# Layer with delta-rule and retention mixing followed by a gated feed-forward network

A Trainium2 kernel in Tile, and a series of changes to it. Each change is traced through the code, then its result is given.

The kernel streams 128-row weight blocks through two `wraw` buffers, splits each into a high and a low float32r part on act and vec, and multiplies with the three products of `mm3` on the tensor engine. Generators spawned on a build-time clock (`Order`) interleave the elementwise work of the delta-rule heads, the retention heads and the feed-forward part with these products; the order in which they emit instructions is the order on the tensor, act, vec and pool queues. PSUM results come from one pool of eight one-bank tiles under the tag `ps`, and most SBUF intermediates come from 64 slots under the tag `s`. In the delta-rule branch `solve` inverts the 32-by-32 diagonal blocks on vec through a DRAM relayout, and `solve_up` joins them into 128-by-128 inverses with small matmuls before `scan` runs the four chunks of each head. Tile's semaphores order writers and readers of each tile across engines, and flags such as `hd["got"]` make a generator emit a reader only after its writer.

## The inputs

The reference program's inputs, by name, type and shape:

~~~text
x: float32 [1, 512, 1024]
g_mix: float32 [1, 1024]
w_in: float32 [1, 1024, 9232]
ret_norm_g: float32 [1, 1024]
dn_conv_w: float32 [1, 4, 3072]
dn_a_log: float32 [1, 8]
dn_dt_bias: float32 [1, 8]
dn_norm_g: float32 [1, 128]
w_ret_br: float32 [1, 1024, 1024]
w_dn_br: float32 [1, 1024, 1024]
w_o: float32 [1, 1024, 1024]
g_ffn: float32 [1, 1024]
w_up: float32 [1, 1024, 5632]
ffn_conv_w: float32 [1, 3, 5632]
ffn_conv_b: float32 [1, 5632]
w_down: float32 [1, 2816, 1024]
g_final: float32 [1024]
~~~

## The kernel

This version passes the check below.

~~~python
import heapq
import math
from contextlib import ExitStack
import numpy as np
import concourse.bacc as bacc
import concourse.bass as bass
import concourse.tile as tile
from concourse import bass_utils, mybir
F32 = mybir.dt.float32
F32R = mybir.dt.float32r
AF = mybir.ActivationFunctionType
ALU = mybir.AluOpType
PSUM = bass.MemoryType.PSUM
DRAM = bass.MemoryType.DRAM
P = 128
T = 512
D = 1024
NT = T // P
KT = D // P
H = 8
RDK = 64
DFF = 2816
NF = DFF // P
EPS = 1e-6
GN_EPS = 1e-5
DK_SCALE = 128 ** -0.5
RQ, RK, RV, RG, DQ, DK_, DV_, DZ, DB, GR, GD = (
    0, 512, 1024, 2048, 3072, 4096, 5120, 6144, 7168, 7184, 8208)
P_CW, P_RG, P_DG, P_FW, P_FB, P_BA, P_GM, P_GF, P_N = 0, 96, 104, 105, 237, 281, 409, 417, 425
C_ID, C_U, C_QD, C_VD, C_GC, C_RC, C_RS, C_N = 0, 128, 256, 768, 776, 780, 1036, 1292
def weight_blocks():
    b = []
    for g in range(2):
        for h in range(4 * g, 4 * g + 4):
            b += [("c", "w_in", o + h * P) for o in (DK_, DQ, DV_)]
        if g == 0:
            for o in (RQ, RK, RV, RV + 512):
                b += [("r", "w_in", 2 * i, o) for i in range(4)]
    b += [("c", "w_in", RG + c * P) for c in range(8)]
    b += [("c", "w_in", DZ + c * P) for c in range(8)]
    for c in range(8):
        b += [("c", "w_in", GD + c * P), ("c", "w_in", GR + c * P),
              ("c", "w_dn_br", c * P), ("c", "w_ret_br", c * P)]
    for o in (0, 512):
        b += [("r", "w_o", 2 * i, o) for i in range(4)]
    for j in range(NF):
        b += [("c", "w_up", j * P), ("c", "w_up", DFF + j * P)]
    for o in (0, 512):
        b += [("r", "w_down", 2 * i, o) for i in range(NF // 2)]
    return b
BLOCKS = weight_blocks()
class Order:
    HOP = 0.2
    def __init__(self):
        self.clock = 0.0
        self.free = {}
        self.tasks = []
        self.n = 0
        self.now = None
        self.done = None
    def issue(self, engine, us):
        at = self.clock if self.now is None else self.now
        self.done = self.free[engine] = max(self.free.get(engine, 0.0), at) + us
    def product(self, us):
        self.clock += us
        self.done = self.clock
    def spawn(self, gen, after=0.0):
        self.n += 1
        heapq.heappush(self.tasks, ((self.clock if self.now is None else self.now) + after, self.n, gen))
    def poll(self):
        while self.tasks and self.tasks[0][0] <= self.clock:
            at, _, gen = heapq.heappop(self.tasks)
            self.now, self.done = at, None
            try:
                more = next(gen) or 0.0
                at = (at if self.done is None else self.done + self.HOP) + more
                self.n += 1
                heapq.heappush(self.tasks, (at, self.n, gen))
            except StopIteration:
                pass
            self.now = None
    def hold(self, cond):
        while not cond():
            self.clock = max(self.clock, self.tasks[0][0])
            self.poll()
TABLES = (AF.Exp, AF.Silu, AF.Sigmoid)
class Engine:
    def __init__(self, order, name, engine, cost):
        self.order, self.name, self.engine, self.cost = order, name, engine, cost
        self.table = None
    def __getattr__(self, op):
        f = getattr(self.engine, op)
        def call(out, *args, **kw):
            n = math.prod((args[0] if op == "bn_stats" else out).shape[1:])
            us = self.cost(n) + (0.09 if "accum_out" in kw else 0.0)
            if len(args) > 1 and args[1] in TABLES and args[1] != self.table:
                self.table = args[1]
                us += 1.3
            self.order.issue(self.name, us)
            return f(out, *args, **kw)
        return call
class Products:
    def __init__(self, order, engine):
        self.order, self.engine = order, engine
    def matmul(self, out, lhsT, rhs, start, stop):
        m = max(lhsT.shape[-1], out.shape[-1])
        if lhsT.dtype == F32R:
            self.order.product(max(256, out.shape[-1]) / 2400)
        else:
            self.order.product(max(2 * m, 4 * out.shape[-1], 64) / 2400)
        self.engine.matmul(out, lhsT, rhs, start=start, stop=stop)
    def transpose(self, out, in_, identity):
        self.order.product(0.108)
        self.engine.transpose(out, in_, identity)
def body(nc, tc, ctx, io):
    sp = nc.sync
    order = Order()
    spawn, poll, hold = order.spawn, order.poll, order.hold
    vec = Engine(order, "vec", nc.vector, lambda n: 0.08 + 0.00104 * n)
    act = Engine(order, "act", nc.scalar, lambda n: 0.12 + 0.00085 * n)
    pool = Engine(order, "pool", nc.gpsimd, lambda n: 0.3 + 0.001 * n)
    pe = Products(order, nc.tensor)
    const = ctx.enter_context(tc.tile_pool(name="const", bufs=1))
    heap = ctx.enter_context(tc.tile_pool(name="heap", bufs=1))
    wp = ctx.enter_context(tc.tile_pool(name="wp", bufs=1))
    mini = ctx.enter_context(tc.tile_pool(name="mini", bufs=1))
    psp = ctx.enter_context(tc.tile_pool(name="psp", bufs=8, space=PSUM))
    dram = ctx.enter_context(tc.tile_pool(name="dram", bufs=1, space=DRAM))
    mix = ExitStack()
    small = mix.enter_context(tc.tile_pool(name="small", bufs=1))
    late = []
    HEAP, HEAP2, RAWB, WB = 64, 20, 2, 4
    def S(name, dt=F32):
        return heap.tile([P, T], dt, name=name, tag="s", bufs=HEAP)
    def S2(name, dt=F32):
        return late[0].tile([P, T], dt, name=name, tag="s2", bufs=HEAP2)
    def s4(name, n=4, bufs=16):
        return mini.tile([P, n], F32, name=name, tag=f"n{n}", bufs=bufs)
    def PS(name):
        return psp.tile([P, T], F32, name=name, tag="ps")
    def v3(ap, n=4):
        return ap.rearrange("p (n f) -> p n f", n=n)
    def bc(ap, f=P):
        return ap.unsqueeze(2).to_broadcast([ap.shape[0], ap.shape[1], f])
    def ck(n, f=P):
        return slice(n * f, (n + 1) * f)
    PW = 0.6
    raws, ready = {}, {}
    count = dict(fetch=0, split=0, take=0)
    def fetch():
        i = count["fetch"]
        if i < len(BLOCKS):
            raws[i] = wp.tile([P, D], F32, name="wraw", tag="wraw", bufs=RAWB)
            sp.dma_start(raws[i], io["w"][i])
            count["fetch"] += 1
    def weights():
        i = count["split"]
        if i == len(BLOCKS):
            return
        count["split"] += 1
        while i not in raws:
            yield 0.3
        raw = raws.pop(i)
        hi = wp.tile([P, D], F32R, name="whi", tag="whi", bufs=WB)
        act.copy(hi, raw)
        yield
        lo = wp.tile([P, D], F32R, name="wlo", tag="wlo", bufs=WB)
        vec.tensor_tensor(lo, raw, hi.bitcast(F32), ALU.subtract)
        ready[i] = (hi, lo)
        yield
        fetch()
    def take(kind):
        i = count["take"]
        count["take"] += 1
        assert BLOCKS[i][0] == kind
        hold(lambda: i in ready)
        hi, lo = ready.pop(i)
        n = 8 if kind == "c" else 2
        return v3(hi, n), v3(lo, n)
    def used():
        spawn(weights(), 0.1)
    def mm3(ps, whi, wlo, xhi, xlo, start, stop):
        pe.matmul(ps, whi, xhi, start=start, stop=False)
        pe.matmul(ps, whi, xlo, start=False, stop=False)
        pe.matmul(ps, wlo, xhi, start=False, stop=stop)
    def dense_c(x, name):
        whi, wlo = take("c")
        ps = PS(name)
        for k in range(KT):
            mm3(ps, whi[:, k], wlo[:, k], x[0][k], x[1][k], k == 0, k == KT - 1)
            poll()
        used()
        return ps
    def dense_c_halves(x, names, ready_half, first=None):
        ws, pss = [], [PS(n) for n in names]
        for hf in range(2):
            c = ck(hf, 256)
            for k in range(KT if first else 0):
                hold(lambda: ready_half(hf, k))
                first(hf, k)
                poll()
            for i, ps in enumerate(pss):
                if hf == 0:
                    ws.append(take("c"))
                for k in range(KT):
                    hold(lambda: ready_half(hf, k))
                    mm3(ps[:, c], ws[i][0][:, k], ws[i][1][:, k], x[0][k][:, c], x[1][k][:, c], k == 0, k == KT - 1)
                    poll()
                if hf:
                    used()
        return pss
    def dense_r(pss, x, k0=0, nb=4, last=KT, done=None, groups=(range(NT),), tail=1):
        blocks = {}
        def block(i, ts):
            if i not in blocks:
                blocks[i] = take("r")
            whi, wlo = blocks[i]
            hold(lambda: x[1][k0 + 2 * i + 1] is not None)
            for t in ts:
                for kk in range(2):
                    k = k0 + 2 * i + kk
                    mm3(pss[t], x[0][k][:, ck(t)], x[1][k][:, ck(t)], whi[:, kk], wlo[:, kk],
                        k == 0, k == last - 1)
                    poll()
        for ts in groups:
            for i in range(nb - tail):
                block(i, ts)
                if ts is groups[-1]:
                    used()
            for t in ts:
                for i in range(nb - tail, nb):
                    block(i, (t,))
                    if t == NT - 1:
                        used()
                spawn(done(t))
    cst = const.tile([P, 256], F32, name="cst")
    cst2 = small.tile([P, C_N - 256], F32, name="cst2")
    prm = const.tile([P, P_N], F32, name="prm")
    ident = cst[:, C_ID:C_ID + P]
    umask = cst[:, C_U:C_U + P]
    ones = const.tile([P, P], F32, name="ones")
    vec.memset(ones, 1.0)
    mhalf = const.tile([P, 4], F32, name="mhalf")
    vec.memset(mhalf, -0.5)
    def rsqrt(out, ms):
        pool.tensor_tensor(out, ms, mhalf[:, :out.shape[1]], ALU.pow)
    def load_rows(src, n, S=S):
        g = [S(f"{n}{i}") for i in range(2)]
        for i in range(2):
            sp.dma_start(g[i], src[ck(i, T)].partition_broadcast(P))
        return g
    def row_scale(ssq, out):
        r = s4("rs", 1)
        vec.scalar_tensor_tensor(r, ssq[:, :1], EPS, ssq[:, 1:], ALU.add, ALU.add)
        yield
        rsqrt(out, r)
    def half_ssq(ssq, i, half, junk):
        if i == 0:
            act.activation(junk, half, AF.Square, scale=1.0 / 32.0, accum_out=ssq[:, i:i + 1])
        else:
            vec.scalar_tensor_tensor(junk, half, 1.0 / 1024.0, half, ALU.mult, ALU.mult, accum_out=ssq[:, i:i + 1])
    def split(dst_hi, dst_lo, src, scale=None):
        if scale is None:
            act.copy(dst_hi, src)
            yield
            vec.tensor_tensor(dst_lo, src, dst_hi.bitcast(F32), ALU.subtract)
        else:
            act.activation(dst_hi, src, AF.Identity, scale=scale)
            yield
            vec.scalar_tensor_tensor(dst_lo, src, scale, dst_hi.bitcast(F32), ALU.mult, ALU.subtract)
    def transpose4(src, name):
        pt = PS(name)
        for n in range(NT):
            pe.transpose(pt[:, ck(n)], src[:, ck(n)], ident)
        return pt
    xv = io["x"].rearrange("(t p) d -> t p d", p=P)
    x_in = [[S(f"x{t}{i}") for i in range(2)] for t in range(NT)]
    alog = const.tile([P, H], F32, name="alog")
    dtb = const.tile([P, H], F32, name="dtb")
    for t in range(NT):
        for i in range(2):
            sp.dma_start(x_in[t][i], xv[t, :, ck(i, T)])
        if t == 0:
            sp.dma_start(cst, io["cst"][:, :256])
        if t == 1:
            sp.dma_start(prm, io["prm"])
    for i in range(RAWB):
        fetch()
    sp.dma_start(alog, io["dn_a_log"].partition_broadcast(P))
    sp.dma_start(dtb, io["dn_dt_bias"].partition_broadcast(P))
    sp.dma_start(cst2, io["cst"][:, 256:])
    xs_all = [None] * NT
    warm = PS("warm")
    for _ in range(16):
        pe.matmul(warm[:, :P], ones, ones, start=True, stop=True)
    order.clock = 0.0
    def norm_in(t):
        xs = [S(f"xs{t}{i}") for i in range(2)]
        ssq = s4("ssqx", 2)
        for i in range(2):
            half_ssq(ssq, i, x_in[t][i], xs[i])
        yield
        rr = s4("rr", 1)
        yield from row_scale(ssq, rr)
        yield
        vec.tensor_scalar(xs[0], x_in[t][0], rr, None, ALU.mult)
        if t < 2:
            act.activation(xs[1], x_in[t][1], AF.Identity, scale=rr)
        else:
            pool.tensor_scalar(xs[1], x_in[t][1], rr, None, ALU.mult)
        xs_all[t] = xs
    for t in range(NT):
        spawn(norm_in(t), (3.4, 4.9, 6.5, 8.0)[t])
    ba_hi = const.tile([P, 8 * 16], F32R, name="ba_hi")
    ba_lo = const.tile([P, 8 * 16], F32R, name="ba_lo")
    spawn(split(ba_hi, ba_lo, prm[:, P_BA:P_BA + P]), 5.5)
    ba_hi, ba_lo = v3(ba_hi, 8), v3(ba_lo, 8)
    for i in range(WB):
        spawn(weights(), (9.5, 11.0, 13.0, 15.0)[i])
    uhi = [S(f"uhi{k}", F32R) for k in range(KT)]
    ulo = [S(f"ulo{k}", F32R) for k in range(KT)]
    u = (uhi, ulo)
    u_ready = set()
    def u_split(hf, k, pt):
        yield from split(uhi[k][:, ck(hf, 256)], ulo[k][:, ck(hf, 256)], pt, prm[:, P_GM + k:P_GM + k + 1])
        u_ready.add((hf, k))
    def u_half(hf):
        while not (xs_all[2 * hf] and xs_all[2 * hf + 1]):
            yield 0.1
        yield 0.5
        for k2 in range(KT // 2):
            pt = PS("pt")
            for kk in range(2):
                k = 2 * k2 + kk
                for t in range(2):
                    pe.transpose(pt[:, ck(2 * kk + t)], xs_all[2 * hf + t][k // 4][:, ck(k % 4)], ident)
            for kk in range(2):
                spawn(u_split(hf, 2 * k2 + kk, pt[:, ck(kk, 256)]), 0.1)
            yield -0.2
    for hf in range(2):
        spawn(u_half(hf), 4.0 + 4.0 * hf)
    def t48(name):
        return const.tile([P, NT, H], F32, name=name)
    def hn(name):
        return const.tile([P, H, NT], F32, name=name)
    def flat(a):
        return a.rearrange("p h n -> p (h n)")
    beta, G, nG, eG, egl, ekd = (hn(n) for n in ("beta", "G", "nG", "eG", "egl", "ekd"))
    g_dram = dram.tile([32, P], F32, name="g_dram")
    e_dram = dram.tile([32, P], F32, name="e_dram")
    have = set()
    def decays(pba):
        ba_c = const.tile([16, T], F32, name="ba_c")
        act.copy(ba_c, pba[:16])
        yield
        pbt = PS("pbt")
        for t in range(NT):
            pe.transpose(pbt[:, ck(t, 16)], ba_c[:, ck(t)], ident[:16, :16])
        ba = const.tile([P, NT, 16], F32, name="ba")
        e = const.tile([P, NT, 16], F32, name="e")
        ea = const.tile([P, H], F32, name="ea")
        yield
        act.activation(ea, alog, AF.Exp)
        vec.tensor_copy(ba, pbt[:, :64].rearrange("p (t c) -> p t c", c=16))
        vec.tensor_tensor(ba[:, :, 8:], ba[:, :, 8:], dtb.unsqueeze(1).to_broadcast([P, NT, H]), ALU.add)
        vec.scalar_tensor_tensor(e, ba, -1.0, ba, ALU.mult, ALU.min)
        yield
        act.activation(e, e, AF.Exp)
        yield
        z, z2, pl = t48("z"), t48("z2"), t48("pl")
        ec = e[:, :, 8:]
        vec.tensor_scalar(z, ec, 2.0, None, ALU.add)
        vec.reciprocal(z, z)
        vec.tensor_tensor(z, z, ec, ALU.mult)
        vec.tensor_tensor(z2, z, z, ALU.mult)
        vec.tensor_scalar(pl, z2, 2.0 / 17.0, 2.0 / 15.0, ALU.mult, ALU.add)
        for m in (13, 11, 9, 7, 5, 3, 1):
            vec.tensor_tensor(pl, pl, z2, ALU.mult)
            vec.tensor_scalar(pl, pl, 2.0 / m, None, ALU.add)
        vec.tensor_tensor(pl, pl, z, ALU.mult)
        vec.scalar_tensor_tensor(pl, ba[:, :, 8:], 0.0, pl, ALU.max, ALU.add)
        gneg = hn("gneg")
        vec.scalar_tensor_tensor(gneg.rearrange("p h n -> p n h"), pl, -1.0,
                                 ea.unsqueeze(1).to_broadcast([P, NT, H]), ALU.mult, ALU.mult)
        num, den = t48("num"), t48("den")
        vec.scalar_tensor_tensor(num, ba[:, :, :8], 0.0, e[:, :, :8], ALU.is_ge, ALU.max)
        vec.tensor_scalar(den, e[:, :, :8], 1.0, None, ALU.add)
        vec.reciprocal(den, den)
        vec.tensor_tensor(beta.rearrange("p h n -> p n h"), num, den, ALU.mult)
        yield 1.0
        pg = PS("pg")
        pe.matmul(pg[:, :32], umask, flat(gneg), start=True, stop=True)
        pe.matmul(pg[:, 32:64], ones, flat(gneg), start=True, stop=True)
        yield
        gl = hn("gl")
        vec.tensor_copy(flat(G), pg[:, :32])
        vec.tensor_copy(flat(gl), pg[:, 32:64])
        vec.tensor_scalar(nG, G, -1.0, None, ALU.mult)
        vec.tensor_tensor(ekd, gl, G, ALU.subtract)
        yield
        act.activation(eG, G, AF.Exp)
        act.activation(egl, gl, AF.Exp)
        act.activation(ekd, ekd, AF.Exp)
        yield
        pgt = PS("pgt")
        pe.transpose(pgt[:32, :P], flat(G), ident)
        pe.transpose(pgt[:32, P:2 * P], flat(eG), ident)
        yield
        gt = const.tile([32, 2 * P], F32, name="gt")
        vec.tensor_copy(gt, pgt[:32, :2 * P])
        sp.dma_start(g_dram, gt[:, :P])
        sp.dma_start(e_dram, gt[:, P:])
        have.add("G")
    em, egb = {}, {}
    def row_of(d, h):
        return d[4 * h:4 * h + 4, :].rearrange("n f -> (n f)").partition_broadcast(P)
    def decay_tiles(hs):
        while "G" not in have:
            yield 0.3
        for h in hs:
            spawn(decay_tile(h))
            yield 0.7
    def decay_tile(h):
        gb = S(f"gb{h}")
        sp.dma_start(gb, row_of(g_dram, h))
        yield 5.0 if h < GH else 2.6
        for n in range(NT):
            act.activation(gb[:, ck(n)], gb[:, ck(n)], AF.Abs, bias=nG[:, h, n:n + 1])
        act.activation(gb, gb, AF.Exp, scale=-1.0)
        yield
        em[h] = gb
    def conv_silu(ps, ci, name):
        w = prm[:, P_CW + 4 * ci:P_CW + 4 * ci + 4]
        acc = S(name)
        act.activation(acc, ps, AF.Identity, scale=w[:, 3:4])
        yield
        for j in (2, 1, 0):
            s = 3 - j
            vec.scalar_tensor_tensor(acc[:, s:], ps[:, :T - s], w[:, j:j + 1], acc[:, s:], ALU.mult, ALU.add)
        yield
        act.activation(acc, acc, AF.Silu)
        yield
        return acc
    GH = 4
    NS = GH * NT
    NP = 4 * NS
    tts = [small.tile([P, NT, P], F32, name=f"tt{i}") for i in range(GH)]
    tas = [small.tile([P, NT, 64], F32, name=f"ta{i}") for i in range(2)]
    def clear():
        for tl in tts + tas:
            pool.memset(tl, 0.0)
            yield 3.0
    spawn(clear(), 30.0)
    a_dram = [dram.tile([4, GH, NT, 32, 32], F32, name=f"a_dram{g}") for g in range(2)]
    x_dram = [dram.tile([4, GH, NT, 32, 32], F32, name=f"x_dram{g}") for g in range(2)]
    R32 = [ck(b, 32) for b in range(4)]
    heads = [dict(h=h, got=set()) for h in range(H)]
    def k_front(hd, ps):
        h = hd["h"]
        kT = hd["kT"] = yield from conv_silu(ps, 8 + h, f"k{h}")
        yield PW
        pkt = transpose4(kT, "pkt")
        pkk = PS("pkk")
        for n in range(NT):
            pe.matmul(pkk[:, ck(n)], kT[:, ck(n)], kT[:, ck(n)], start=True, stop=True)
        yield -0.8
        A = hd["A"] = S(f"A{h}")
        ktok = hd["ktok"] = S(f"ktok{h}")
        ssk = s4("ssk")
        for n in range(NT):
            act.activation(A[:, ck(n)], pkt[:, ck(n)], AF.Square, accum_out=ssk[:, n:n + 1])
        while "G" not in have:
            yield 0.3
        for n in range(NT):
            act.activation(ktok[:, ck(n)], pkt[:, ck(n)], AF.Identity, scale=ekd[:, h, n:n + 1])
        yield -0.9
        vec.tensor_scalar(ssk, ssk, EPS, None, ALU.add)
        rk = s4("rk")
        yield
        rsqrt(rk, ssk)
        yield
        while h not in em:
            yield 0.3
        c1, c2, s = (mini.tile([P, 4], F32, name=n, tag=n, bufs=10) for n in ("c1", "c2", "sr"))
        vec.tensor_tensor(c1, beta[:, h], rk, ALU.mult)
        vec.tensor_tensor(s, c1, rk, ALU.mult)
        vec.scalar_tensor_tensor(c2, s, -1.0, eG[:, h], ALU.mult, ALU.mult)
        for n in range(NT):
            vec.scalar_tensor_tensor(A[:, ck(n)], pkk[:, ck(n)], s[:, n:n + 1], em[h][:, ck(n)], ALU.mult, ALU.mult)
        yield
        pool.affine_select(v3(em[h]), v3(em[h]), [[0, NT], [1, P]], ALU.is_ge, 0.0, base=0, channel_multiplier=-1)
        hd["c1"], hd["c2"] = c1, c2
        yield
        for b in range(4):
            sp.dma_start(a_dram[h // GH][b, h % GH].rearrange("n i j -> i n j"), v3(A)[R32[b], :, R32[b]])
        hd["got"].add("k")
    def q_front(hd, ps):
        h = hd["h"]
        qT = hd["qT"] = yield from conv_silu(ps, h, f"q{h}")
        yield PW
        pqt = transpose4(qT, "pqt")
        yield
        ssq = s4("ssqq")
        junk = S("junk")
        for n in range(NT):
            act.activation(junk[:, ck(n)], pqt[:, ck(n)], AF.Square, accum_out=ssq[:, n:n + 1])
        yield
        vec.tensor_scalar(ssq, ssq, EPS, None, ALU.add)
        rq = s4("rq")
        yield
        rsqrt(rq, ssq)
        yield
        rqs = hd["rqs"] = mini.tile([P, 4], F32, name="rqs", tag="rqs", bufs=10)
        vec.tensor_scalar(rqs, rq, DK_SCALE, None, ALU.mult)
        while "k" not in hd["got"]:
            yield 0.3
        gb = S(f"egb{h}")
        sp.dma_start(gb, row_of(e_dram, h))
        pqk = PS("pqk")
        for n in range(NT):
            pe.matmul(pqk[:, ck(n)], hd["kT"][:, ck(n)], qT[:, ck(n)], start=True, stop=True)
        yield
        hd["attn"] = em.pop(h)
        vec.tensor_tensor(hd["attn"], pqk, hd["attn"], ALU.mult)
        yield 1.5
        vec.tensor_tensor(qT, qT, gb, ALU.mult)
        hd["got"].add("q")
    def v_front(hd, ps):
        vT = yield from conv_silu(ps, 16 + hd["h"], f"v{hd['h']}")
        while "k" not in hd["got"]:
            yield 0.3
        yield PW
        pvt = transpose4(vT, "pvt")
        yield
        hd["vtok"] = S(f"vtok{hd['h']}")
        for n in range(NT):
            act.activation(hd["vtok"][:, ck(n)], pvt[:, ck(n)], AF.Identity, scale=hd["c1"][:, n:n + 1])
        hd["got"].add("v")
    def solve(g):
        group = heads[g * GH:(g + 1) * GH]
        while not all("k" in hd["got"] for hd in group):
            yield 0.3
        while g > 0 and not all("o" in hd["got"] for hd in heads[(g - 1) * GH:g * GH]):
            yield 0.3
        sa = [heap.tile([P, 32, 16], F32, name=f"sa{i}", tag="s", bufs=HEAP) for i in range(2)]
        adv = a_dram[g].rearrange("b h n i j -> (b h n) i j")
        for i in range(2):
            sp.dma_start(sa[i][:NP], adv[:, :, ck(i, 16)])
        xx = small.tile([P, 32, 32], F32, name="xx", tag="xx", bufs=1)
        tmp = small.tile([P, 32, 32], F32, name="xtmp", tag="xtmp", bufs=1)
        pool.memset(xx[:NP], 0.0)
        pool.memset(xx.rearrange("p a b -> p (a b)")[:NP, ::33], 1.0)
        yield 6.0
        for j in range(31):
            shp = [NP, j + 1, 31 - j]
            a = sa[j // 16][:NP, j + 1:, j % 16].unsqueeze(1).to_broadcast(shp)
            tv, xv_ = tmp[:NP, :j + 1, j + 1:], xx[:NP, :j + 1, j + 1:]
            vec.tensor_tensor(tv, a, xx[:NP, :j + 1, j:j + 1].to_broadcast(shp), ALU.mult)
            vec.tensor_tensor(xv_, xv_, tv, ALU.subtract)
            yield
        sp.dma_start(x_dram[g].rearrange("b h n i j -> (b h n) (i j)"), xx[:NP].rearrange("p a b -> p (a b)"))
        for i, hd in enumerate(group):
            for b in range(4):
                sp.dma_start(tts[i][R32[b], :, R32[b]], x_dram[g][b, i].rearrange("n j i -> j n i"))
        yield 6.5
        for i, hd in enumerate(group):
            spawn(solve_up(hd, i), i * 5.0)
    def solve_up(hd, i):
        tt, ta, A = tts[i], tas[i % 2], v3(hd["A"])
        R = R32
        while i >= 2 and "up" not in heads[hd["h"] - 2]["got"]:
            yield 0.3
        for b, c in ((0, 0), (1, 1), (2, 0)):
            vec.transpose(ta[R[b], :, ck(c, 32)], tt[R[b], :, R[b]])
        pm, pn = PS("pm0"), PS("pn0")
        for n in range(NT):
            c = ck(n, 32)
            pe.matmul(pm[:32, c], A[R[1], n, R[0]], tt[R[1], n, R[1]], start=True, stop=True)
            pe.matmul(pn[:32, c], A[R[3], n, R[2]], tt[R[3], n, R[3]], start=True, stop=True)
        yield
        m1 = S("m1")
        vec.tensor_scalar(m1[R[0], :128], pm[:32, :128], -1.0, None, ALU.mult)
        vec.tensor_scalar(m1[R[2], :128], pn[:32, :128], -1.0, None, ALU.mult)
        yield PW
        pm, pn = PS("pm1"), PS("pn1")
        for n in range(NT):
            c = ck(n, 32)
            pe.matmul(pm[:32, c], ta[R[0], n, :32], m1[R[0], c], start=True, stop=True)
            pe.matmul(pn[:32, c], ta[R[2], n, :32], m1[R[2], c], start=True, stop=True)
            pe.matmul(pm[:32, ck(8 + n, 32)], m1[R[0], c], ta[R[0], n, :32], start=True, stop=True)
        yield
        act.copy(tt[R[0], :, R[1]], v3(pm[:32, :128]))
        act.copy(tt[R[2], :, R[3]], v3(pn[:32, :128]))
        act.copy(ta[R[1], :, :32], v3(pm[:32, 256:384]))
        yield 0.3
        pm = PS("pm2")
        for n in range(NT):
            pe.matmul(pm[:64, ck(n, 64)], A[64:, n, :64], tt[64:, n, 64:], start=True, stop=True)
        yield
        vec.tensor_scalar(m1[:64, 128:384], pm[:64, :256], -1.0, None, ALU.mult)
        yield 0.3
        pm = PS("pm3")
        for n in range(NT):
            pe.matmul(pm[:64, ck(n, 64)], ta[:64, n], m1[:64, 128 + n * 64:192 + n * 64], start=True, stop=True)
        yield
        act.copy(tt[:64, :, 64:], v3(pm[:64, :256]))
        hd["got"].add("up")
        while not {"q", "v"} <= hd["got"]:
            yield 0.3
        yield 0.3
        yield from scan(hd, i)
    doT = {}
    def scan(hd, i):
        h = hd["h"]
        o = S(f"o{h}")
        ssqo = s4("ssqo")
        st = None
        for n in range(NT):
            c = ck(n)
            ps = v3(PS("psc"))
            R = hd["vtok"][:, c]
            if n > 0:
                pe.matmul(ps[:, 0], hd["kT"][:, c], st, start=True, stop=True)
                yield
                R = small.tile([P, P], F32, name="R", tag="R", bufs=5)
                vec.scalar_tensor_tensor(R, ps[:, 0], hd["c2"][:, n:n + 1], hd["vtok"][:, c], ALU.mult, ALU.add)
                yield
            pe.matmul(ps[:, 1], tts[i][:, n], R, start=True, stop=True)
            yield
            vn = small.tile([P, P], F32, name="vn", tag="vn", bufs=5)
            act.copy(vn, ps[:, 1])
            yield
            if n < NT - 1:
                pe.matmul(ps[:, 3], hd["ktok"][:, c], vn, start=True, stop=True)
            if n > 0:
                pe.matmul(ps[:, 2], hd["qT"][:, c], st, start=True, stop=False)
            pe.matmul(ps[:, 2], hd["attn"][:, c], vn, start=(n == 0), stop=True)
            yield
            if n < NT - 1:
                sn = small.tile([P, P], F32, name="Sn", tag="Sn", bufs=8)
                if n == 0:
                    vec.tensor_copy(sn, ps[:, 3])
                else:
                    vec.scalar_tensor_tensor(sn, st, egl[:, h, n:n + 1], ps[:, 3], ALU.mult, ALU.add)
                st = sn
            act.activation(o[:, c], ps[:, 2], AF.Identity, scale=hd["rqs"][:, n:n + 1])
            spawn(scan_ssq(o[:, c], ssqo[:, n:n + 1]), 0.4)
            yield
        yield 0.8
        ms = s4("mso")
        vec.tensor_scalar(ms, ssqo, 1.0 / P, EPS, ALU.mult, ALU.add)
        r = s4("ro")
        yield
        rsqrt(r, ms)
        yield
        vec.tensor_tensor(v3(o), v3(o), bc(r), ALU.mult)
        hd["got"].add("o")
        yield PW
        pt = transpose4(o, "pot")
        yield
        d = S(f"doT{h}")
        act.activation(d, pt, AF.Identity, scale=prm[:, P_DG:P_DG + 1])
        doT[h] = d
    def scan_ssq(o, ssq):
        junk = small.tile([P, P], F32, name="junk", tag="junk", bufs=2)
        act.activation(junk, o, AF.Square, accum_out=ssq)
        yield
    rc = cst2[:, C_RC - 256:C_RC].rearrange("p (t c) -> p t c", t=NT)
    rs = cst2[:, C_RS - 256:C_RS].rearrange("p (t c) -> p t c", t=NT)
    qdec = cst2[:, C_QD - 256:C_QD - 256 + T]
    vdec = cst2[:, C_VD - 256:C_VD - 248]
    gch = cst2[:, C_GC - 256:C_GC - 252]
    rqT, rkT, krot = [None] * NT, [None] * NT, [None] * NT
    rv = [[None, None] for _ in range(NT)]
    def rotary(ps, t, name):
        def hv(a):
            return a.rearrange("p (h c) -> p h c", c=64)
        x, y = S(name), S("roty")
        v, yv = hv(ps), hv(y)
        vec.tensor_tensor(hv(x), v, rc[:, t].unsqueeze(1).to_broadcast([P, 8, 64]), ALU.mult)
        vec.tensor_tensor(yv[:, :, :32], v[:, :, 32:], rs[:, t, :32].unsqueeze(1).to_broadcast([P, 8, 32]), ALU.mult)
        vec.tensor_tensor(yv[:, :, 32:], v[:, :, :32], rs[:, t, 32:].unsqueeze(1).to_broadcast([P, 8, 32]), ALU.mult)
        vec.tensor_tensor(x, x, y, ALU.add)
        return x
    def rq_front(pss):
        def done(t):
            x = rotary(pss[t], t, "qrot")
            yield PW
            pt = transpose4(x, "prqT")
            yield
            q = S(f"rqT{t}")
            vec.tensor_tensor(q, pt, qdec, ALU.mult)
            rqT[t] = v3(q)
        return done
    def rk_front(pss):
        def done(t):
            x = rotary(pss[t], t, f"krot{t}")
            yield PW
            pt = transpose4(x, "prkT")
            yield
            k = S(f"rkT{t}")
            act.copy(k, pt)
            rkT[t], krot[t] = v3(k), v3(x)
        return done
    def rv_front(c):
        def of(pss):
            def done(t):
                v = S(f"rv{t}{c}")
                vec.tensor_tensor(v3(v), v3(pss[t]), bc(vdec[:, 4 * c:4 * c + 4]), ALU.mult)
                rv[t][c] = v
                yield
            return done
        return of
    roT = {}
    states = {}
    def ret_scores(h):
        hp, e = divmod(h, 2)
        r = ck(e, 64)
        ps = PS("prs")
        for n in range(NT):
            pe.matmul(ps[:, ck(n)], rkT[n][r, hp], rqT[n][r, hp], start=True, stop=True)
        yield
        sT = S("sT")
        vec.tensor_tensor(v3(sT), v3(ps), umask.unsqueeze(1).to_broadcast([P, NT, P]), ALU.mult)
        return sT
    def ret_state(hp):
        sts = states[hp] = [None]
        for n in range(NT - 1):
            vv = rv[n][hp // 2][:, slice((2 * hp % 4) * P, (2 * hp % 4 + 2) * P)]
            pk = PS("pkv")
            pe.matmul(pk[:, :256], krot[n][:, hp], vv, start=True, stop=True)
            yield
            st = small.tile([P, P], F32, name="rS", tag="rS", bufs=7)
            for e in range(2):
                r = ck(e, 64)
                if n == 0:
                    vec.tensor_copy(st[r], pk[r, ck(e)])
                else:
                    vec.tensor_tensor(st[r], pk[r, ck(e)], sts[n][r], ALU.add)
            yield
            act.activation(st, st, AF.Identity, scale=gch[:, hp:hp + 1])
            sts.append(st)
            yield
    def ret_out(h, sT):
        hp, e = divmod(h, 2)
        r = ck(e, 64)
        po = PS("pro")
        st6 = small.tile([P, NT, 6], F32, name="st6", tag="st6", bufs=4)
        mv = small.tile([P, NT, 2], F32, name="mv", tag="mv", bufs=4)
        for n in range(NT):
            vv = rv[n][hp // 2][:, ck(h % 4)]
            pe.matmul(po[:, ck(n)], sT[:, ck(n)], vv, start=True, stop=(n == 0))
            if n > 0:
                pe.matmul(po[:, ck(n)], rqT[n][r, hp], states[hp][n][r], start=False, stop=True)
        yield
        for n in range(NT):
            vec.bn_stats(st6[:, n], po[:, ck(n)])
        for n in range(NT):
            vec.bn_aggr(mv[:, n], st6[:, n])
        rr, var = s4("rgn"), s4("rvar")
        vec.tensor_scalar(var, mv[:, :, 1], GN_EPS, None, ALU.add)
        yield
        rsqrt(rr, var)
        yield
        ro = S("ro")
        for n in range(NT):
            vec.tensor_scalar(ro[:, ck(n)], po[:, ck(n)], mv[:, n, 0:1], rr[:, n:n + 1], ALU.subtract, ALU.mult)
        yield PW
        pt = transpose4(ro, "proT")
        yield
        d = S(f"roT{h}")
        act.activation(d, pt, AF.Identity, scale=prm[:, P_RG + h:P_RG + h + 1])
        roT[h] = d
    def ret_back():
        while any(a is None for a in (*rqT, *rkT, *(b for a in rv for b in a))):
            yield 0.3
        for hp in range(4):
            sTs = []
            for h in (2 * hp, 2 * hp + 1):
                sTs.append((yield from ret_scores(h)))
            yield from ret_state(hp)
            for h in (2 * hp, 2 * hp + 1):
                spawn(ret_out(h, sTs[h % 2]))
                yield 2.0
            yield 1.0
    pba = PS("pba")
    def ba_part(hf, k):
        c = ck(hf, 256)
        mm3(pba[:16, c], ba_hi[:, k], ba_lo[:, k], uhi[k][:, c], ulo[k][:, c], k == 0, k == KT - 1)
        if hf and k == KT - 1:
            spawn(decays(pba), 0.2)
    spawn(decay_tiles(range(GH)))
    def dn_front(g):
        for hd in heads[g * GH:(g + 1) * GH]:
            fronts = (k_front, q_front, v_front)
            names = ("pk", "pq", "pv")
            if hd["h"] == 0:
                pss = dense_c_halves(u, names[:2], lambda hf, k: (hf, k) in u_ready, ba_part)
                for f, ps in zip(fronts, pss):
                    spawn(f(hd, ps))
                fronts, names = fronts[2:], names[2:]
            for f, n in zip(fronts, names):
                spawn(f(hd, dense_c(u, n)))
        spawn(solve(g))
    dn_front(0)
    for front in (rq_front, rk_front, rv_front(0), rv_front(1)):
        if front is rk_front:
            spawn(decay_tiles(range(GH, H)), 45.0)
        pss = [PS("pr") for _ in range(NT)]
        dense_r(pss, u, done=front(pss))
    spawn(ret_back())
    dn_front(1)
    dd, rr_ = ([None] * 8, [None] * 8), ([None] * 8, [None] * 8)
    def gate_out(ps, c, src, x, name):
        sz = S("sz")
        act.activation(sz, ps, AF.Silu)
        while c not in src:
            yield 0.3
        yield
        vec.tensor_tensor(sz, sz, src.pop(c), ALU.mult)
        hi, lo = S(f"{name}h{c}", F32R), S(f"{name}l{c}", F32R)
        yield
        yield from split(hi, lo, sz)
        x[0][c], x[1][c] = hi, lo
    for src, x, name in ((roT, rr_, "rr"), (doT, dd, "dd")):
        for c in range(8):
            spawn(gate_out(dense_c(u, "pz"), c, src, x, name))
    hold(lambda: not order.tasks)
    mix.close()
    late.append(ctx.enter_context(tc.tile_pool(name="heap2", bufs=1, reuse_waits="tile")))
    m = ([None] * 8, [None] * 8)
    def merge(c, sgs, pys):
        for sg, py in zip(sgs, pys):
            vec.tensor_tensor(sg, sg, py, ALU.mult)
        vec.tensor_tensor(sgs[0], sgs[0], sgs[1], ALU.add)
        hi, lo = S2(f"mh{c}", F32R), S2(f"ml{c}", F32R)
        yield
        yield from split(hi, lo, sgs[0])
        m[0][c], m[1][c] = hi, lo
    def sigmoid(sg, ps):
        act.activation(sg, ps, AF.Sigmoid)
        yield
    for c in range(8):
        sgs, pys = [], []
        for _ in range(2):
            ps = dense_c(u, "pgate")
            sg = S2("sg")
            spawn(sigmoid(sg, ps))
            sgs.append(sg)
        for x in (dd, rr_):
            pys.append(dense_c(x, "py"))
        spawn(merge(c, sgs, pys))
    hold(lambda: not order.tasks)
    h1 = [[S(f"h1_{t}{i}") for i in range(2)] for t in range(NT)]
    for t in range(NT):
        for i in range(2):
            sp.dma_start(h1[t][i], xv[t, :, ck(i, T)])
    u2hi = [S(f"u2hi{k}", F32R) for k in range(KT)]
    u2lo = [S(f"u2lo{k}", F32R) for k in range(KT)]
    ssqs = [s4("ssq1", 2) for _ in range(NT)]
    def o_done(pss, i):
        def done(t):
            vec.tensor_tensor(h1[t][i], pss[t], h1[t][i], ALU.add)
            yield
            junk = S("junk")
            half_ssq(ssqs[t], i, h1[t][i], junk)
            if i == 0:
                return
            yield
            rr = s4("rr", 1)
            yield from row_scale(ssqs[t], rr)
            yield
            for i2 in range(2):
                xs = S("hs")
                vec.tensor_scalar(xs, h1[t][i2], rr, None, ALU.mult)
                spawn(u2_out(t, i2, xs), 0.6 * (i2 + 1))
        return done
    u2_ready = set()
    def u2_out(t, k4, xs):
        pt = transpose4(xs, "pt")
        yield
        for kk in range(4):
            k = 4 * k4 + kk
            spawn(u2_split(t, k, pt[:, ck(kk)]))
    def u2_split(t, k, ps):
        yield from split(u2hi[k][:, ck(t)], u2lo[k][:, ck(t)], ps, prm[:, P_GF + k:P_GF + k + 1])
        u2_ready.add((t, k))
    for i in range(2):
        pss = [PS("po") for _ in range(NT)]
        dense_r(pss, m, done=o_done(pss, i), groups=((0, 1), (2, 3)) if i else (range(NT),))
    u2 = (u2hi, u2lo)
    def ffn_conv(ps, ci):
        w = prm[:, P_FW + 3 * ci:P_FW + 3 * ci + 3]
        acc = S2("acc")
        act.activation(acc, ps, AF.Identity, scale=w[:, 2:3], bias=prm[:, P_FB + ci:P_FB + ci + 1])
        yield
        for j in (1, 0):
            s = 2 - j
            vec.scalar_tensor_tensor(acc[:, s:], ps[:, :T - s], w[:, j:j + 1], acc[:, s:], ALU.mult, ALU.add)
        yield
        return acc
    aa = ([None] * NF, [None] * NF)
    gate = {}
    def ffn_a(j, ps):
        a = yield from ffn_conv(ps, j)
        act.activation(a, a, AF.Silu)
        gate[j] = a
        yield
    def ffn_b(j, ps):
        b = yield from ffn_conv(ps, NF + j)
        while j not in gate:
            yield 0.3
        vec.tensor_tensor(b, gate.pop(j), b, ALU.mult)
        SA = S if j < 15 else S2
        hi, lo = SA(f"ah{j}", F32R), SA(f"al{j}", F32R)
        yield
        yield from split(hi, lo, b)
        aa[0][j], aa[1][j] = hi, lo
    def u2_half(hf, k):
        return (2 * hf, k) in u2_ready and (2 * hf + 1, k) in u2_ready
    pss = dense_c_halves(u2, ("pa", "pb", "pa"), u2_half)
    spawn(ffn_a(0, pss[0]))
    spawn(ffn_b(0, pss[1]))
    spawn(ffn_a(1, pss[2]))
    spawn(ffn_b(1, dense_c(u2, "pb")))
    for j in range(2, NF):
        spawn(ffn_a(j, dense_c(u2, "pa")))
        spawn(ffn_b(j, dense_c(u2, "pb")))
    hold(lambda: aa[1][NF - 3] is not None)
    gfin = load_rows(io["g_final"], "gfin")
    ov = io["out"].rearrange("(t p) d -> t p d", p=P)
    ssqf = [s4("ssqf", 2) for _ in range(NT)]
    def f_done(pss, i):
        def done(t):
            vec.tensor_tensor(h1[t][i], pss[t], h1[t][i], ALU.add)
            yield
            junk = S("junk")
            act.activation(junk, h1[t][i], AF.Square, scale=1.0 / 32.0, accum_out=ssqf[t][:, i:i + 1])
            hg[t][i] = S("hg")
            vec.tensor_tensor(hg[t][i], h1[t][i], gfin[i], ALU.mult)
            if i == 0:
                return
            yield
            rr = s4("rr", 1)
            yield from row_scale(ssqf[t], rr)
            yield
            act.activation(hg[t][0], hg[t][0], AF.Identity, scale=rr)
            vec.tensor_scalar(hg[t][1], hg[t][1], rr, None, ALU.mult)
            for k in range(2):
                sp.dma_start(ov[t, :, ck(k, T)], hg[t][k])
        return done
    hg = [[None, None] for _ in range(NT)]
    for i in range(2):
        pss = [PS("pd") for _ in range(NT)]
        dense_r(pss, aa, 0, NF // 2, NF, f_done(pss, i), tail=4 if i else 1)
    hold(lambda: not order.tasks)
def constants():
    f8 = np.float64
    idx = np.arange(P, dtype=f8)
    c = np.zeros((P, C_N), np.float32)
    c[:, C_ID:C_ID + P] = np.eye(P)
    c[:, C_U:C_U + P] = idx[:, None] <= idx[None, :]
    gamma = 1.0 - 2.0 ** (-5.0 - np.arange(H, dtype=f8))
    qd = gamma[:, None] ** (idx[None, :] + 1.0) * RDK ** -0.5
    for hp in range(4):
        for e in range(2):
            c[64 * e:64 * e + 64, C_QD + hp * P:C_QD + (hp + 1) * P] = qd[2 * hp + e]
            c[64 * e:64 * e + 64, C_GC + hp] = gamma[2 * hp + e] ** P
    c[:, C_VD:C_VD + H] = gamma[None, :] ** -(idx[:, None] + 1.0)
    inv = (np.float32(10000.0) ** (-np.arange(0, RDK, 2, dtype=np.float32) / np.float32(RDK))).astype(np.float32)
    ang = (np.arange(T, dtype=np.float32)[:, None] * inv[None, :]).astype(f8)
    cos = np.concatenate([np.cos(ang)] * 2, 1).reshape(NT, P, RDK).transpose(1, 0, 2)
    sin = np.concatenate([-np.sin(ang), np.sin(ang)], 1).reshape(NT, P, RDK).transpose(1, 0, 2)
    c[:, C_RC:C_RC + 256] = cos.reshape(P, 256)
    c[:, C_RS:C_RS + 256] = sin.reshape(P, 256)
    return c
def pack_weights(ws):
    w = np.empty((len(BLOCKS), P, D), np.float32)
    for i, b in enumerate(BLOCKS):
        if b[0] == "c":
            m = ws[b[1]][:, b[2]:b[2] + P].reshape(KT, P, P)
        else:
            m = ws[b[1]][b[2] * P:(b[2] + 2) * P, b[3]:b[3] + 512].reshape(2, P, 512)
        w[i] = m.transpose(1, 0, 2).reshape(P, D)
    return w
def pack_params(g_mix, g_ffn, dn_conv_w, ret_norm_g, dn_norm_g, ffn_conv_w, ffn_conv_b, w_in):
    p = np.empty((P, P_N), np.float32)
    p[:, P_GM:P_GM + 8] = g_mix.reshape(KT, P).T
    p[:, P_GF:P_GF + 8] = g_ffn.reshape(KT, P).T
    p[:, P_CW:P_CW + 96] = dn_conv_w.T.reshape(24, P, 4).transpose(1, 0, 2).reshape(P, 96)
    p[:, P_RG:P_RG + 8] = ret_norm_g.reshape(8, P).T
    p[:, P_DG] = dn_norm_g
    p[:, P_FW:P_FW + 132] = ffn_conv_w.T.reshape(44, P, 3).transpose(1, 0, 2).reshape(P, 132)
    p[:, P_FB:P_FB + 44] = ffn_conv_b.reshape(44, P).T
    p[:, P_BA:P_BA + P] = w_in[:, DB:DB + 16].reshape(KT, P, 16).transpose(1, 0, 2).reshape(P, P)
    return p
def kernel(**inputs):
    a = {k: np.asarray(v) for k, v in inputs.items()}
    ws = {k: a[k][0] for k in ("w_in", "w_dn_br", "w_ret_br", "w_o", "w_up", "w_down")}
    arrays = {
        "x": np.ascontiguousarray(a["x"][0]),
        "w": pack_weights(ws),
        "prm": pack_params(a["g_mix"][0], a["g_ffn"][0], a["dn_conv_w"][0], a["ret_norm_g"][0], a["dn_norm_g"][0],
                           a["ffn_conv_w"][0], a["ffn_conv_b"][0], ws["w_in"]),
        "cst": constants(),
        "g_final": np.ascontiguousarray(a["g_final"]),
        "dn_a_log": np.ascontiguousarray(a["dn_a_log"][0]),
        "dn_dt_bias": np.ascontiguousarray(a["dn_dt_bias"][0]),
    }
    nc = bacc.Bacc("TRN2", target_bir_lowering=False, num_devices=1, dynamic_dma_scratch_size=64)
    io = {k: nc.dram_tensor(k, v.shape, F32, kind="ExternalInput").ap() for k, v in arrays.items()}
    io["out"] = nc.dram_tensor("out", (T, D), F32, kind="ExternalOutput").ap()
    with tile.TileContext(nc) as tc:
        with ExitStack() as ctx:
            et = mybir.EngineType
            ctx.enter_context(tc.manual_schedule(engines={et.PE, et.Activation, et.DVE, et.Pool}))
            body(nc, tc, ctx, io)
    r = bass_utils.run_bass_kernel_spmd(nc, [arrays], core_ids=[0])
    return r.results[0]["out"].reshape(1, T, D)
~~~

## The check

Each version is built for the chip and then run in the instruction-level simulator with its race detector on. The run must end, and the outputs must be finite and agree with the reference within bounds. A version can fail by a data race (a PSUM bank conflict among them), a semaphore race, a deadlock, NaN or inf, wrong values, a read of memory that it has not written, or a refusal by the build. The simulator fills memory that was never written with NaN and refuses most reads of bytes that still belong to an earlier tile. Tile gives a tile its slot at its first write; tiles of one tag take their slots in the order in which the code first writes them, while other ready work may be reordered; a deadlock over slots is found when the kernel is built.

## Change 1, to the kernel above

~~~diff
--- before.py
+++ after.py
@@ -572,25 +572,25 @@
             yield 0.3
         for b, c in ((0, 0), (1, 1), (2, 0)):
             vec.transpose(ta[R[b], :, ck(c, 32)], tt[R[b], :, R[b]])
-        pm, pn = PS("pm0"), PS("pn0")
+        pm = PS("pm0")
         for n in range(NT):
             c = ck(n, 32)
             pe.matmul(pm[:32, c], A[R[1], n, R[0]], tt[R[1], n, R[1]], start=True, stop=True)
-            pe.matmul(pn[:32, c], A[R[3], n, R[2]], tt[R[3], n, R[3]], start=True, stop=True)
+            pe.matmul(pm[:32, ck(4 + n, 32)], A[R[3], n, R[2]], tt[R[3], n, R[3]], start=True, stop=True)
         yield
         m1 = S("m1")
         vec.tensor_scalar(m1[R[0], :128], pm[:32, :128], -1.0, None, ALU.mult)
-        vec.tensor_scalar(m1[R[2], :128], pn[:32, :128], -1.0, None, ALU.mult)
+        vec.tensor_scalar(m1[R[2], :128], pm[R[1], :128], -1.0, None, ALU.mult)
         yield PW
-        pm, pn = PS("pm1"), PS("pn1")
+        pm = PS("pm1")
         for n in range(NT):
             c = ck(n, 32)
             pe.matmul(pm[:32, c], ta[R[0], n, :32], m1[R[0], c], start=True, stop=True)
-            pe.matmul(pn[:32, c], ta[R[2], n, :32], m1[R[2], c], start=True, stop=True)
+            pe.matmul(pm[R[1], c], ta[R[2], n, :32], m1[R[2], c], start=True, stop=True)
             pe.matmul(pm[:32, ck(8 + n, 32)], m1[R[0], c], ta[R[0], n, :32], start=True, stop=True)
         yield
         act.copy(tt[R[0], :, R[1]], v3(pm[:32, :128]))
-        act.copy(tt[R[2], :, R[3]], v3(pn[:32, :128]))
+        act.copy(tt[R[2], :, R[3]], v3(pm[R[1], :128]))
         act.copy(ta[R[1], :, :32], v3(pm[:32, 256:384]))
         yield 0.3
         pm = PS("pm2")
~~~

In solve_up, pm0/pn0 and pm1/pn1 are each merged into one PSUM tile, with the second product of pm0 placed in columns ck(4 + n, 32) and that of pm1 in partitions R[1]. Two things are to be checked: whether pm[R[1], :128] of pm1 is written by the ta[R[2], n, :32] products before act.copy, and whether the second vec.tensor_scalar reads the region of pm0 that the A[R[3], n, R[2]] products write.

In the pm1 loop the `ta[R[2], n, :32]` products go to `pm[R[1], c]`. With `c = ck(n, 32)` and n from 0 to 3 they fill columns 0 to 127 of partitions 32 to 63. `act.copy` reads `pm[R[1], :128]` after that loop, which is the same region, so this place holds.

In pm0 the `A[R[3], n, R[2]]` products go to `pm[:32, ck(4 + n, 32)]`: partitions 0 to 31, columns 128 to 255. The second `vec.tensor_scalar` reads partitions 32 to 63, which no pm0 matmul writes. That is a fault, but the matmul loop stands before it.

In that loop, at n = 0, one stationary operand sits on partitions 32 to 63 and the next on 96 to 127. These are two row tiles, and both write partitions 0 to 31 of one bank. The second reads only A and the DMA-filled `tt[R[3], n, R[3]]`, so no wait ties it to the first. The Trainium skill, "PSUM — Partial Sum Buffer", states that different row tiles collide in one bank and quadrant unless software orders them. Disjoint columns do not help: the two writes race.

Verdict: it fails with a data race.

Result: the version failed with a data race.

~~~text
PsumBankConflict: PSUM bank conflict (core 0): PE WRITE(pm0_1787) and the earlier PE WRITE(pm0_1787) both use PSUM bank 0, partitions 0-31, and nothing orders them: the earlier instruction is PE instruction #826 and engine PE is only synchronized with PE instructions through #792. PSUM collision: two Tensor Engine matmuls from different row tiles (stationary operands at SBUF partitions 32 and 96, tiling mode 32x32) write the same PSUM bank quadrant (partitions 0-31 and 0-31) without ordering. The PE array runs different row tiles of one tiling mode concurrently; on trn2 this is NRT error 1004 (PSUM_COLLISION) at 4 or more fp32 columns per matmul and silently wrong sums at 1-2 columns. Order the two with a semaphore wait, or put them on different banks. (neuron-cc's scheduler fences such pairs, in a pass concourse does not run; Tile serializes the accesses to each PSUM bank.)
[cut]
~~~

## Change 2, to the kernel above

~~~diff
--- before.py
+++ after.py
@@ -572,25 +572,25 @@
             yield 0.3
         for b, c in ((0, 0), (1, 1), (2, 0)):
             vec.transpose(ta[R[b], :, ck(c, 32)], tt[R[b], :, R[b]])
-        pm, pn = PS("pm0"), PS("pn0")
+        pm = PS("pm0")
         for n in range(NT):
             c = ck(n, 32)
             pe.matmul(pm[:32, c], A[R[1], n, R[0]], tt[R[1], n, R[1]], start=True, stop=True)
-            pe.matmul(pn[:32, c], A[R[3], n, R[2]], tt[R[3], n, R[3]], start=True, stop=True)
+            pe.matmul(pm[R[1], c], A[R[3], n, R[2]], tt[R[3], n, R[3]], start=True, stop=True)
         yield
         m1 = S("m1")
         vec.tensor_scalar(m1[R[0], :128], pm[:32, :128], -1.0, None, ALU.mult)
-        vec.tensor_scalar(m1[R[2], :128], pn[:32, :128], -1.0, None, ALU.mult)
+        vec.tensor_scalar(m1[R[2], :128], pm[R[1], :128], -1.0, None, ALU.mult)
         yield PW
-        pm, pn = PS("pm1"), PS("pn1")
+        pm = PS("pm1")
         for n in range(NT):
             c = ck(n, 32)
             pe.matmul(pm[:32, c], ta[R[0], n, :32], m1[R[0], c], start=True, stop=True)
-            pe.matmul(pn[:32, c], ta[R[2], n, :32], m1[R[2], c], start=True, stop=True)
+            pe.matmul(pm[R[1], c], ta[R[2], n, :32], m1[R[2], c], start=True, stop=True)
             pe.matmul(pm[:32, ck(8 + n, 32)], m1[R[0], c], ta[R[0], n, :32], start=True, stop=True)
         yield
         act.copy(tt[R[0], :, R[1]], v3(pm[:32, :128]))
-        act.copy(tt[R[2], :, R[3]], v3(pn[:32, :128]))
+        act.copy(tt[R[2], :, R[3]], v3(pm[R[1], :128]))
         act.copy(ta[R[1], :, :32], v3(pm[:32, 256:384]))
         yield 0.3
         pm = PS("pm2")
~~~

In solve_up, the pairs pm0/pn0 and pm1/pn1 each become one PSUM tile, with the second product of each pair placed in partitions R[1]. Two things are to be checked: whether each start=True matmul into pm leaves the results in the other quadrant and columns intact, and whether the reads of pm[R[1], :128] cover exactly what the matmuls into pm[R[1], c] wrote.

Every matmul into pm0 and pm1 is a complete product with `start=True, stop=True`. The Trainium skill, "PSUM — Partial Sum Buffer", says such a start clears written-bits, not data, over the bank in the quadrants written, and that different column tiles may write disjoint partitions of a bank at once. In pm0 the row tiles at partitions 32 and 96 write quadrants 0 and 1. In pm1 quadrant 1 is written from row tile 64. Quadrant 0 has two groups, columns 0 to 127 and 256 to 383, both with stationary operands on `R[0]`, hence one row tile. Nothing accumulates later, so all results stay intact.

The writes to `pm[R[1], c]` cover `ck(n, 32)` for n = 0 to 3: columns 0 to 127 of partitions 32 to 63. That is exactly `pm[R[1], :128]`. vec puts it in `m1[R[2], :128]`, on the partitions of `ta[R[2], n, :32]`, with chunk n at column 32n. In pm1, `v3` gives [32, 4, 32], the shape and block order of `tt[R[2], :, R[3]]`. Both reads cover what was written.

Verdict: it passes the check.

Result: the version passed the check.

## Change 3, on top of change 2

~~~diff
--- before.py
+++ after.py
@@ -590,7 +590,7 @@
             pe.matmul(pm[:32, ck(8 + n, 32)], m1[R[0], c], ta[R[0], n, :32], start=True, stop=True)
         yield
         act.copy(tt[R[0], :, R[1]], v3(pm[:32, :128]))
-        act.copy(tt[R[2], :, R[3]], v3(pm[R[1], :128]))
+        act.copy(tt[R[2], :, R[3]], v3(pm[:32, 128:256]))
         act.copy(ta[R[1], :, :32], v3(pm[:32, 256:384]))
         yield 0.3
         pm = PS("pm2")
~~~

The act.copy that fills tt[R[2], :, R[3]] in solve_up now takes its source from pm[:32, 128:256] instead of pm[R[1], :128]. Two things are to be checked: whether pm1's columns 128:256 on partitions 0 to 31 hold the ta[R[2], n, :32] products when act.copy reads them, and whether the source viewed by v3 matches tt[R[2], :, R[3]] in shape and block order.

Three groups of matmuls write pm1, each for n = 0 to 3. `pm[:32, c]` covers columns 0 to 127 of partitions 0 to 31. `pm[R[1], c]` covers columns 0 to 127 of partitions 32 to 63 and holds the `ta[R[2], n, :32]` products. `pm[:32, ck(8 + n, 32)]` covers columns 256 to 383 of partitions 0 to 31. No instruction writes columns 128 to 255 of pm1 in any partition.

pm1 is a `ps` tile in one of eight banks, and before `solve_up` starts the twelve dense products of four heads and their `pkt` transposes have gone through those banks. The bytes at `pm[:32, 128:256]` therefore still belong to an earlier tile. The first `act.copy` reads written data; the second meets these bytes, and the simulator refuses the read. A chip would return stale data.

The view `v3(pm[:32, 128:256])` is [32, 4, 32], as is `tt[R[2], :, R[3]]`, with chunk n in block n. Shape and order agree, so nothing stops the build; the source is simply a region that pm1 never fills.

Verdict: it reads memory that it has not written, or goes out of bounds.

Result: the version read memory that it had not written, or went out of bounds.

~~~text
RuntimeError: Attempt to read data for psum tensor pm1_1817 (id: 67) accessed memory that's potentially conflicting with
  - pr_1424 (line 140, 
~~~

## Change 4, on top of change 2

~~~diff
--- before.py
+++ after.py
@@ -586,7 +586,7 @@
         for n in range(NT):
             c = ck(n, 32)
             pe.matmul(pm[:32, c], ta[R[0], n, :32], m1[R[0], c], start=True, stop=True)
-            pe.matmul(pm[R[1], c], ta[R[2], n, :32], m1[R[2], c], start=True, stop=True)
+            pe.matmul(pm[:32, ck(4 + n, 32)], ta[R[2], n, :32], m1[R[2], c], start=True, stop=True)
             pe.matmul(pm[:32, ck(8 + n, 32)], m1[R[0], c], ta[R[0], n, :32], start=True, stop=True)
         yield
         act.copy(tt[R[0], :, R[1]], v3(pm[:32, :128]))
~~~

In solve_up, the ta[R[2], n, :32] by m1[R[2], c] products of pm1 are now written to pm[:32, ck(4 + n, 32)] instead of pm[R[1], c]. Two things are to be checked: whether the three groups of matmuls into pm1 occupy disjoint columns of partitions 0 to 31, and whether the act.copy into tt[R[2], :, R[3]] reads the region those products were written to.

The three groups into pm1 now use `ck(n, 32)`, `ck(4 + n, 32)` and `ck(8 + n, 32)`: columns 0 to 127, 128 to 255 and 256 to 383, all on partitions 0 to 31. The columns are disjoint. The stationary operands are `ta[R[0], n, :32]` on partitions 0 to 31, `ta[R[2], n, :32]` on 64 to 95, and `m1[R[0], c]` on 0 to 31. The first and second groups thus run from different row tiles into one quadrant of one bank.

At n = 0 the first matmul needs `m1[R[0], :128]` and the second needs `m1[R[2], :128]`. Both come from vec instructions that precede the loop, so the second waits for vec and not for the first matmul. The Trainium skill, "PSUM — Partial Sum Buffer", leaves the ordering of such row tiles to software, and different columns of the bank still collide. The two writes race.

The `act.copy` into `tt[R[2], :, R[3]]` still reads `pm[R[1], :128]`, partitions 32 to 63, which nothing in pm1 writes any more. This second fault stands after the loop, so the race at n = 0 is met first.

Verdict: it fails with a data race.

Result: the version failed with a data race.

~~~text
PsumBankConflict: PSUM bank conflict (core 0): PE WRITE(pm1_1817) and the earlier PE WRITE(pm1_1817) both use PSUM bank 5, partitions 0-31, and nothing orders them: the earlier instruction is PE instruction #846 and engine PE is only synchronized with PE instructions through #833. PSUM collision: two Tensor Engine matmuls from different row tiles (stationary operands at SBUF partitions 0 and 64, tiling mode 32x32) write the same PSUM bank quadrant (partitions 0-31 and 0-31) without ordering. The PE array runs different row tiles of one tiling mode concurrently; on trn2 this is NRT error 1004 (PSUM_COLLISION) at 4 or more fp32 columns per matmul and silently wrong sums at 1-2 columns. Order the two with a semaphore wait, or put them on different banks. (neuron-cc's scheduler fences such pairs, in a pass concourse does not run; Tile serializes the accesses to each PSUM bank.)
[cut]
~~~

## Change 5, on top of change 2

~~~diff
--- before.py
+++ after.py
@@ -580,7 +580,7 @@
         yield
         m1 = S("m1")
         vec.tensor_scalar(m1[R[0], :128], pm[:32, :128], -1.0, None, ALU.mult)
-        vec.tensor_scalar(m1[R[2], :128], pm[R[1], :128], -1.0, None, ALU.mult)
+        vec.tensor_scalar(m1[R[2], :128], pm[:32, 128:256], -1.0, None, ALU.mult)
         yield PW
         pm = PS("pm1")
         for n in range(NT):
~~~

The vec.tensor_scalar that fills m1[R[2], :128] in solve_up now reads pm[:32, 128:256] instead of pm[R[1], :128]. Two things are to be checked: whether the A[R[3], n, R[2]] products of pm0 lie in columns 128:256 of partitions 0 to 31, and whether m1[R[2], c] holds the negated product for chunk n when the pm1 matmuls read it.

The pm0 loop writes two regions for n = 0 to 3. `pm[:32, c]` fills columns 0 to 127 of partitions 0 to 31 with the `A[R[1], n, R[0]]` products. `pm[R[1], c]` fills columns 0 to 127 of partitions 32 to 63 with the `A[R[3], n, R[2]]` products. Both use `c = ck(n, 32)`, so column 127 is the last that pm0 receives. The new source `pm[:32, 128:256]` lies wholly outside both regions.

pm0 is a `ps` tile in one of eight banks that all PSUM tiles share, and the dense products of four heads have passed through them before `solve_up` starts. Columns 128 to 255 therefore still hold an earlier tile's bytes. The first `vec.tensor_scalar` reads written data; the second reads those bytes, and the simulator refuses it.

`m1[R[2], c]` is chunk n of what that instruction writes, and the pm1 matmul with `ta[R[2], n, :32]` consumes it. The destination and its chunk order are right, but its contents would be negated leftovers. On a chip `tt[R[2], :, R[3]]` would get wrong values.

Verdict: it reads memory that it has not written, or goes out of bounds.

Result: the version read memory that it had not written, or went out of bounds.

~~~text
RuntimeError: Attempt to read data for psum tensor pm0_1787 (id: 66) accessed memory that's potentially conflicting with
  - prkT_1643 (line 140, 
~~~

## Change 6, on top of change 2

~~~diff
--- before.py
+++ after.py
@@ -284,16 +284,13 @@
             sp.dma_start(cst, io["cst"][:, :256])
         if t == 1:
             sp.dma_start(prm, io["prm"])
-    for i in range(RAWB):
+            fetch()
+    for i in range(1, RAWB):
         fetch()
     sp.dma_start(alog, io["dn_a_log"].partition_broadcast(P))
     sp.dma_start(dtb, io["dn_dt_bias"].partition_broadcast(P))
     sp.dma_start(cst2, io["cst"][:, 256:])
     xs_all = [None] * NT
-    warm = PS("warm")
-    for _ in range(16):
-        pe.matmul(warm[:, :P], ones, ones, start=True, stop=True)
-    order.clock = 0.0
     def norm_in(t):
         xs = [S(f"xs{t}{i}") for i in range(2)]
         ssq = s4("ssqx", 2)
@@ -304,19 +301,16 @@
         yield from row_scale(ssq, rr)
         yield
         vec.tensor_scalar(xs[0], x_in[t][0], rr, None, ALU.mult)
-        if t < 2:
-            act.activation(xs[1], x_in[t][1], AF.Identity, scale=rr)
-        else:
-            pool.tensor_scalar(xs[1], x_in[t][1], rr, None, ALU.mult)
+        act.activation(xs[1], x_in[t][1], AF.Identity, scale=rr)
         xs_all[t] = xs
     for t in range(NT):
-        spawn(norm_in(t), (3.4, 4.9, 6.5, 8.0)[t])
+        spawn(norm_in(t), (3.4, 4.9, 8.0, 9.5)[t])
     ba_hi = const.tile([P, 8 * 16], F32R, name="ba_hi")
     ba_lo = const.tile([P, 8 * 16], F32R, name="ba_lo")
     spawn(split(ba_hi, ba_lo, prm[:, P_BA:P_BA + P]), 5.5)
     ba_hi, ba_lo = v3(ba_hi, 8), v3(ba_lo, 8)
     for i in range(WB):
-        spawn(weights(), (9.5, 11.0, 13.0, 15.0)[i])
+        spawn(weights(), (7.6, 11.5, 13.0, 14.5)[i])
     uhi = [S(f"uhi{k}", F32R) for k in range(KT)]
     ulo = [S(f"ulo{k}", F32R) for k in range(KT)]
     u = (uhi, ulo)
~~~

The first weight fetch moves up beside the prm load, the warm matmuls and the order.clock reset are removed, norm_in always scales xs[1] on act, and several spawn delays change. Two things are to be checked: whether the new act order of norm_in and weights() leaves no cyclic wait among act, vec and sp, and whether order.clock and the wraw fetch count start as the spawned tasks need.

In `norm_in` act emits the Square of `half_ssq` and, after `yield from row_scale(ssq, rr)`, the Identity into `xs[1]`. Here ssq comes from act and vec, r from vec and rr from pool, each emitted before its reader. The first `weights()`, at 7.6, puts `act.copy(hi, raw)` ahead of `norm_in(2)`, at 8.0. That copy waits only for block 0's load, which goes into a free slot, and the x loads wait for nothing on act or vec. whi and wlo have four slots for four spawned `weights()`; a fifth comes from `used()`, after the block's matmuls are emitted. `x_in`, `xs`, `uhi` and `ulo` need 32 of the 64 `s` slots. Each of these waits points to something emitted earlier, so no circle closes.

`Order` starts with `clock = 0.0`. Before the spawns only DMAs and `vec.memset` run, and `issue` does not move clock. `fetch()` runs once at `t == 1` and once in `range(1, RAWB)`: two blocks for two wraw slots. The rising delays give blocks 0 to 3 in order. Blocks 2 and 3 loop, where they must, until the `fetch()` that ends `weights()` for 0 and 1, and `u_half(1)` loops until `xs_all[3]` is set.

Verdict: it passes the check.

Result: the version passed the check.

## Change 7, on top of change 2

~~~diff
--- before.py
+++ after.py
@@ -395,7 +395,6 @@
         gl = hn("gl")
         vec.tensor_copy(flat(G), pg[:, :32])
         vec.tensor_copy(flat(gl), pg[:, 32:64])
-        vec.tensor_scalar(nG, G, -1.0, None, ALU.mult)
         vec.tensor_tensor(ekd, gl, G, ALU.subtract)
         yield
         act.activation(eG, G, AF.Exp)
@@ -425,9 +424,10 @@
         sp.dma_start(gb, row_of(g_dram, h))
         yield 5.0 if h < GH else 2.6
         for n in range(NT):
-            act.activation(gb[:, ck(n)], gb[:, ck(n)], AF.Abs, bias=nG[:, h, n:n + 1])
-        act.activation(gb, gb, AF.Exp, scale=-1.0)
-        yield
+            vec.tensor_scalar(gb[:, ck(n)], gb[:, ck(n)], G[:, h, n:n + 1], None, ALU.subtract)
+        vec.scalar_tensor_tensor(gb, gb, -1.0, gb, ALU.mult, ALU.min)
+        yield
+        act.activation(gb, gb, AF.Exp)
         em[h] = gb
     def conv_silu(ps, ci, name):
         w = prm[:, P_CW + 4 * ci:P_CW + 4 * ci + 4]
@@ -445,7 +445,7 @@
     NS = GH * NT
     NP = 4 * NS
     tts = [small.tile([P, NT, P], F32, name=f"tt{i}") for i in range(GH)]
-    tas = [small.tile([P, NT, 64], F32, name=f"ta{i}") for i in range(2)]
+    tas = [small.tile([P, NT, 64], F32, name=f"ta{i}") for i in range(GH)]
     def clear():
         for tl in tts + tas:
             pool.memset(tl, 0.0)
~~~

decay_tile now forms the negated absolute difference on vec and applies a plain Exp, the write of nG is dropped, and tas grows from two tiles to GH. Two things are to be checked: whether gb holds minus the absolute difference of the g_dram row and G when Exp reads it, and whether each tas tile used by solve_up is zeroed beforehand and free of an earlier head's readers.

`decay_tile` starts only once "G" is in `have`, after G is copied and `g_dram` is written, and its DMA fills gb with head h's row. For each chunk vec subtracts the column `G[:, h, n:n + 1]`, giving d. The next line forms (d times -1) min d, which is minus |d| for either sign of d. Source and destination coincide exactly. Exp is emitted after that, and `em[h] = gb` after Exp, so readers in `k_front` come later and wait on the tile. The Abs line was nG's only reader, so the unwritten nG is read nowhere.

`solve_up` still takes `tas[i % 2]`, so it uses only `tas[0]` and `tas[1]`. They stay fifth and sixth in `tts + tas`. `clear` begins at 30.0 and reaches them before `solve_up`, which follows twelve dense products of 5.12 each and `solve`'s 31 steps. Head i >= 2 waits for "up" of `heads[hd["h"] - 2]`, set after the last matmul reading ta; `solve(1)` waits for "o" of all four earlier heads. The two extra tiles cost 2 KiB per partition and are only zeroed. `small` then takes about 38 KiB, less than the 40 KiB of `heap2`, which is opened after `small` is closed, so the space suffices.

Verdict: it passes the check.

Result: the version passed the check.
